# A change to a kernel

A Trainium2 kernel in Tile. Each change is traced through the code before it is run; then its result is given, and at the end why.

## The reference

~~~python
import numpy as np
def setup_inputs():
    batch, seq, hidden, n_heads = (16, 512, 768, 12)
    head_dim = hidden // n_heads
    return {'x': np.random.randn(batch, seq, hidden).astype(np.float32), 'weight': np.random.randn(hidden, hidden).astype(np.float32), 'cos': np.random.randn(seq, head_dim).astype(np.float32), 'sin': np.random.randn(seq, head_dim).astype(np.float32), 'n_heads': n_heads}
def reference(x: np.ndarray, weight: np.ndarray, cos: np.ndarray, sin: np.ndarray, n_heads: int) -> np.ndarray:
    batch, seq, hidden = x.shape
    head_dim = hidden // n_heads
    y = np.matmul(x, weight)
    y = y.reshape(batch, seq, n_heads, head_dim)
    y1, y2 = (y[..., :head_dim // 2].copy(), y[..., head_dim // 2:].copy())
    cos_exp = cos[np.newaxis, :, np.newaxis, :].copy()
    sin_exp = sin[np.newaxis, :, np.newaxis, :].copy()
    cos1, cos2 = (cos_exp[..., :head_dim // 2].copy(), cos_exp[..., head_dim // 2:].copy())
    sin1, sin2 = (sin_exp[..., :head_dim // 2].copy(), sin_exp[..., head_dim // 2:].copy())
    out1 = y1 * cos1 - y2 * sin1
    out2 = y2 * cos2 + y1 * sin2
    out = np.concatenate([out1, out2], axis=-1)
    return out.reshape(batch, seq, hidden).astype(np.float32)
import numpy as _np_drawn
_drawn = setup_inputs
def setup_inputs():
    _np_drawn.random.seed(54217700)
    return _drawn()
~~~

## The kernel

This version passes the check below.

~~~python
from contextlib import ExitStack
import numpy as np
import concourse.bass as bass
import concourse.tile as tile
from concourse import mybir
from concourse.bass import ds, ts
from concourse._compat import with_exitstack
FP32 = mybir.dt.float32
FP16 = mybir.dt.float16
MULT = mybir.AluOpType.mult
ADD = mybir.AluOpType.add
@with_exitstack
def kernel_body(
    ctx: ExitStack,
    tc: tile.TileContext,
    x: bass.AP,
    weight: bass.AP,
    cos: bass.AP,
    sin: bass.AP,
    n_heads: int,
    out: bass.AP,
):
    nc = tc.nc
    P = nc.NUM_PARTITIONS
    B, S, H = x.shape
    NH = int(n_heads)
    D = H // NH
    HD = D // 2
    R = 32
    NQ = P // R
    NT = H // (2 * P)
    SB = S // P
    NP = B * SB // 2
    CHUNKS = [(t, e) for t in range(NT) for e in range(2)]
    AHEAD = 7
    ALONE = 4
    BLOCKS = (8, 11, 14, 17, 20, 22, 24, 26, 28, 30)
    def where(n, s):
        return 2 * (n // SB) + s, n % SB
    konst = ctx.enter_context(tc.tile_pool(name="konst", bufs=1))
    ident = konst.tile([P, P], FP16)
    cold = konst.tile([P, 512], FP16)
    sin_sb = konst.tile([P, SB, D], FP32)
    csn = konst.tile([P, 2, SB, D], FP32)
    w_raw = konst.tile([P, NT, 2, H], FP32)
    w_sb = konst.tile([P, NT, 2, H], FP16)
    xpool = ctx.enter_context(tc.tile_pool(name="xpool", bufs=8))
    bpool = ctx.enter_context(tc.tile_pool(name="bpool", bufs=2))
    cpool = ctx.enter_context(tc.tile_pool(name="cpool", bufs=6))
    tpool = ctx.enter_context(tc.tile_pool(name="tpool", bufs=11))
    rpool = ctx.enter_context(tc.tile_pool(name="rpool", bufs=3))
    opool = ctx.enter_context(tc.tile_pool(name="opool", bufs=6))
    pt_pool = ctx.enter_context(tc.tile_pool(name="pt", bufs=2, space=bass.MemoryType.PSUM))
    py_pool = ctx.enter_context(tc.tile_pool(name="py", bufs=2, space=bass.MemoryType.PSUM))
    cold_ps = pt_pool.tile([P, 512], FP32, tag="pt", name="cold_ps")
    xss, x16, xTT, psys, tqs, ovs = {}, {}, {}, {}, {}, {}
    def copy(eng, o, i_):
        if eng is nc.scalar:
            eng.copy(out=o, in_=i_)
        else:
            eng.tensor_copy(out=o, in_=i_)
    def load(n, s):
        b, r = where(n, s)
        xss[n, s] = xpool.tile([P, H], FP32, tag="xs", name="xs")
        nc.sync.dma_start(
            out=xss[n, s], in_=x[b].rearrange("(p r) h -> r p h", r=SB)[r]
        )
    def load_pair(n):
        if n >= NP:
            return
        if n not in BLOCKS:
            load(n, 0)
            load(n, 1)
            return
        b, r = where(n, 0)
        xb = bpool.tile([P, 2, H], FP32, tag="xb", name="xb")
        src = x[b : b + 2].rearrange("b (j a r) (q k) -> r q a (b j) k", r=SB, a=R, q=NQ)
        dst = xb.rearrange("p s (j k) -> p (s j) k", j=NQ)
        for q in (0, 2, 1, 3):
            nc.sync.dma_start(out=dst[ts(q, R)], in_=src[r, q])
        xss[n, 0], xss[n, 1] = xb[:, 0], xb[:, 1]
    wv = weight.rearrange("(p t e) n -> t e p n", t=NT, e=2)
    def load_w(t, e):
        nc.sync.dma_start(out=w_raw[:, t, e], in_=wv[t, e])
    def cast_w(t, e):
        nc.vector.tensor_copy(out=w_sb[:, t, e], in_=w_raw[:, t, e])
    def cast(n, s, eng):
        xc = cpool.tile([P, H], FP16, tag="xc", name="xc")
        x16[n, s] = xc
        src = xss.pop((n, s))
        if n in BLOCKS:
            src = src.rearrange("p (j a t e) -> p t (j a) e", j=NQ, t=NT, e=2)
        else:
            src = src.rearrange("p (m t e) -> p t m e", t=NT, e=2)
        copy(eng, xc.rearrange("p (t m e) -> p t m e", t=NT, e=2), src)
    def transpose(n, s, eng):
        xc = x16.pop((n, s)).rearrange("p (t m e) -> p t e m", t=NT, e=2)
        pt = pt_pool.tile([P, NT, 2, P], FP16, tag="pt", name="pt")
        for t, e in CHUNKS:
            nc.tensor.transpose(pt[:, t, e, :], xc[:, t, e, :], ident)
        xT = tpool.tile([P, NT, 2, P], FP16, tag="xT", name="xT")
        copy(eng, xT, pt)
        xTT[n, s] = xT
    def transpose_blocks(n, s):
        xT = tpool.tile([P, NT, P, 2], FP16, tag="xT", name="xT")
        nc.vector.transpose(
            out=xT.bitcast(FP32).rearrange("p t m e -> p (t m e)"),
            in_=x16.pop((n, s)).bitcast(FP32),
        )
        xTT[n, s] = xT.rearrange("p t m e -> p t e m")
    def psum(n, s):
        if n < NP - ALONE:
            if n not in psys:
                psys[n] = py_pool.tile([P, 3, 512], FP32, tag="psy", name="psy")
                if n < 2:
                    nc.tensor.matmul(
                        psys[n][:, 1], cold[:, 0:P], cold, start=True, stop=False
                    )
            cut = 512 if s == 0 else 256
            return [
                (psys[n][:, s, ds(s * 256, cut)], 0, cut, n < 2 and s == 1),
                (psys[n][:, s + 1, 0 : H - cut], cut, H, n < 2 and s == 0),
            ]
        if (n, s) not in psys:
            if (2 * (n - NP + ALONE) + s) % 3 == 1:
                psys[n, s] = [
                    pt_pool.tile([P, 512], FP32, tag="pt", name="psz") for _ in (0, 1)
                ]
            else:
                ps = py_pool.tile([P, 3, 512], FP32, tag="psy", name="psy")
                psys[n, s] = [ps[:, 0], ps[:, 1]]
        lo, hi = psys[n, s]
        return [(lo, 0, 512, False), (hi[:, 0 : H - 512], 512, H, False)]
    def mm(n, s, t, e):
        for ps, lo, hi, joined in psum(n, s):
            nc.tensor.matmul(
                ps,
                xTT[n, s][:, t, e, :],
                w_sb[:, t, e, lo:hi],
                start=((t, e) == CHUNKS[0] and not joined),
                stop=((t, e) == CHUNKS[-1] and not (joined and s == 0)),
            )
    def rope(n, c0, c1, ps):
        r = n % SB
        nh = (c1 - c0) // D
        if n not in tqs:
            tqs[n] = rpool.tile([P, 2, 2 * H], FP32, tag="tq", name="tq")
            ovs[n] = opool.tile([P, 2 * H], FP32, tag="ov", name="ov")
        nc.vector.tensor_tensor(
            out=tqs[n][:, :, c0:c1].rearrange("p j (h d) -> p j h d", d=D),
            in0=ps.rearrange("p (h d) -> p h d", d=D)
            .unsqueeze(1).broadcast_to((P, 2, nh, D)),
            in1=csn[:, :, r, :].unsqueeze(2).broadcast_to((P, 2, nh, D)),
            op=MULT,
        )
    def add(n, c0, c1, eng):
        w = c1 - c0
        tq = tqs[n][:, :, ds(c0, w)]
        eng.tensor_tensor(
            out=ovs[n][:, ds(c0, w)].rearrange("p (h t d) -> p h t d", t=2, d=HD),
            in0=tq[:, 0].rearrange("p (h t d) -> p h t d", t=2, d=HD),
            in1=tq[:, 1].rearrange("p (h t d) -> p h t d", t=2, d=HD)[:, :, ::-1, :],
            op=ADD,
        )
    def rope_pair(n, step=2 * H):
        ps = psys[n].rearrange("p b n -> p (b n)")
        for c in range(0, 2 * H, step):
            rope(n, c, c + step, ps[:, ds(c, step)])
            add(n, c, c + step, nc.gpsimd)
    def rope_alone(n, s):
        for ps, lo, hi, _ in psum(n, s):
            rope(n, s * H + lo, s * H + hi, ps)
    def rope_last(n, s):
        (ps, _, cut, _), (pz, _, _, _) = psum(n, s)
        c0, c1, c2 = s * H, s * H + cut, (s + 1) * H
        rope(n, c1, c2, pz)
        add(n, c1, c2, nc.gpsimd)
        nh = cut // D
        q = tqs[n][:, 1, c0:c1]
        ph = ps.rearrange("p (h d) -> p h d", d=D)
        for o, j in ((q.rearrange("p (h d) -> p h d", d=D), 1), (ph, 0)):
            nc.vector.tensor_tensor(
                out=o, in0=ph, op=MULT,
                in1=csn[:, j, n % SB, :].unsqueeze(1).broadcast_to((P, nh, D)),
            )
        nc.vector.tensor_tensor(
            out=ovs[n][:, c0:c1].rearrange("p (h t d) -> p h t d", t=2, d=HD),
            in0=ps.rearrange("p (h t d) -> p h t d", t=2, d=HD),
            in1=q.rearrange("p (h t d) -> p h t d", t=2, d=HD)[:, :, ::-1, :],
            op=ADD,
        )
        store(n, nc.sync, c0, c1)
        store(n, nc.scalar, c1, c2)
    def store(n, eng, c0=0, c1=2 * H):
        b, r = where(n, 0)
        dst = out.rearrange("b (p r) h -> r p b h", r=SB)[r, :, b : b + 2]
        src = ovs[n].rearrange("p (b h) -> p b h", b=2)
        if c1 - c0 < 2 * H:
            s = c0 // H
            dst = dst[:, s, c0 - s * H : c1 - s * H]
            src = src[:, s, c0 - s * H : c1 - s * H]
        eng.dma_start(out=dst, in_=src)
    def warm(k):
        for _ in range(k):
            nc.tensor.matmul(cold_ps, cold[:, 0:P], cold, start=True, stop=True)
    ctx.enter_context(tc.manual_schedule())
    id_dram = nc.inline_tensor(np.eye(P, dtype=np.float16), name="identity")
    nc.vector.memset(cold, 0.0)
    nc.scalar.dma_start(out=ident, in_=id_dram.ap())
    for n in (0, 1):
        load_pair(n)
    for t, e in CHUNKS:
        load_w(t, e)
    nc.sync.dma_start(out=csn[:, 0], in_=cos.rearrange("(p r) d -> p r d", r=SB))
    nc.sync.dma_start(out=sin_sb, in_=sin.rearrange("(p r) d -> p r d", r=SB))
    for n in range(2, AHEAD):
        load_pair(n)
    done = {"cast": 4, "turn": 4}
    def upto(what, k):
        k += min(6, max(0, k - 31) // 4)
        while done[what] < min(k, 2 * NP):
            n, s = divmod(done[what], 2)
            done[what] += 1
            if what == "cast":
                cast(n, s, nc.scalar)
            elif n in BLOCKS:
                transpose_blocks(n, s)
            else:
                transpose(n, s, nc.scalar)
    warm(10)
    cast(0, 0, nc.vector)
    cast(0, 1, nc.scalar)
    transpose(0, 0, nc.vector)
    warm(2)
    transpose(0, 1, nc.scalar)
    cast(1, 0, nc.vector)
    cast(1, 1, nc.scalar)
    warm(2)
    transpose(1, 0, nc.vector)
    warm(2)
    transpose(1, 1, nc.scalar)
    for k, c in enumerate(CHUNKS):
        cast_w(*c)
        mm(0, 0, *c)
        mm(0, 1, *c)
        if k > 0:
            mm(1, 0, *CHUNKS[k - 1])
    nc.vector.tensor_copy(out=csn[:, 1, :, 0:HD], in_=sin_sb[:, :, HD:D])
    nc.vector.tensor_scalar_mul(
        out=csn[:, 1, :, HD:D], in0=sin_sb[:, :, 0:HD], scalar1=-1.0
    )
    rope_pair(0)
    upto("cast", 6)
    mm(1, 0, *CHUNKS[-1])
    upto("turn", 5)
    for c in CHUNKS:
        mm(1, 1, *c)
    upto("cast", 7)
    upto("turn", 6)
    upto("cast", 8)
    rope_pair(1)
    for n in range(2, NP):
        load_pair(n + AHEAD - 2)
        for s in (0, 1):
            for c in CHUNKS:
                mm(n, s, *c)
            upto("turn", 2 * n + s + 3)
            upto("cast", 2 * n + s + 5)
            if n >= NP - ALONE:
                if (n, s) != (NP - 1, 1):
                    rope_alone(n, s)
                    add(n, s * H, (s + 1) * H, nc.gpsimd)
                    store(n, nc.scalar, s * H, (s + 1) * H)
        if n < NP - ALONE:
            if n >= 3:
                store(n - 3, nc.scalar)
            rope_pair(n, H if n == NP - ALONE - 1 else 2 * H)
        if n == NP - ALONE - 1:
            for m in (n - 2, n - 1, n):
                store(m, nc.scalar)
    rope_last(NP - 1, 1)
_INS = ['x', 'weight', 'cos', 'sin', 'n_heads']
_OUTS = [((16, 512, 768), 'float32')]
_NUMBERS = {'n_heads': 12}
def kernel(**inputs):
    import numpy as _np
    import concourse.bacc as _bacc
    import concourse.tile as _tile
    from concourse import mybir as _mybir
    from concourse.bass_utils import run_bass_kernel_spmd as _run
    nc = _bacc.Bacc("TRN2", target_bir_lowering=False, num_devices=1)
    arrays, args = {}, []
    for name in _INS:
        if name in _NUMBERS:
            args.append(_NUMBERS[name])
            continue
        a = _np.ascontiguousarray(inputs[name])
        if a.dtype.kind in "iu":
            a = a.astype(_np.int64)
        arrays[f"in_{name}_dram"] = a
        args.append(nc.dram_tensor(f"in_{name}_dram", a.shape, _mybir.dt.from_np(a.dtype), kind="ExternalInput").ap())
    for i, (shape, dtype) in enumerate(_OUTS):
        dt = _mybir.dt.from_np(_np.dtype(dtype))
        args.append(nc.dram_tensor(f"out_{i}_dram", shape, dt, kind="ExternalOutput").ap())
    with _tile.TileContext(nc) as tc:
        kernel_body(tc, *args)
    r = _run(nc, [arrays], core_ids=[0])
    got = tuple(r.results[0][f"out_{i}_dram"] for i in range(len(_OUTS)))
    return got[0]
~~~

## The check

Each version is built for the chip and then run in the instruction-level simulator with its race detector on. The run must end, and the outputs must be finite and agree with the reference within bounds. A version can fail by a data race, a semaphore race, a deadlock, NaN or inf, wrong values, a read of memory that it has not written, or a refusal by the build. The simulator fills memory that was never written with NaN and refuses most reads of bytes that still belong to an earlier tile. Tile gives a tile its slot at its first write; tiles of one tag take their slots in the order in which the code first writes them, while other ready work may be reordered; a deadlock over slots is found when the kernel is built. The race detector takes semaphore waits and drains, with what follows from them, as order. Queue order serves between TensorE's matmuls and transposes, except in the row-tile case below; on another engine it does not order a compute instruction's write after an earlier compute instruction's read, whatever the distance. It also counts as data races, when nothing orders them, two engines on one PSUM bank and 32-partition quadrant, reads included; two matmuls from different row tiles of one tiling mode into one bank and quadrant; and two Pool instructions in which different Q7 cores both read or both write the same 16 partitions, the cores being counted from each operand's start partition. A wait on an engine's compute instruction covers its earlier compute instructions. Most reads of SBUF or PSUM bytes last written under another tensor's name are refused, padding included.

## Change 1, to the kernel above

~~~diff
--- before.py
+++ after.py
@@ -34,7 +34,7 @@
     CHUNKS = [(t, e) for t in range(NT) for e in range(2)]
     AHEAD = 7
     ALONE = 4
-    BLOCKS = (8, 11, 14, 17, 20, 22, 24, 26, 28, 30)
+    BLOCKS = range(7, NP - 2, 2)
     def where(n, s):
         return 2 * (n // SB) + s, n % SB
     konst = ctx.enter_context(tc.tile_pool(name="konst", bufs=1))
@@ -66,19 +66,18 @@
             out=xss[n, s], in_=x[b].rearrange("(p r) h -> r p h", r=SB)[r]
         )
     def load_pair(n):
-        if n >= NP:
-            return
-        if n not in BLOCKS:
-            load(n, 0)
-            load(n, 1)
-            return
+        for s in (0, 1):
+            if n < NP and n not in BLOCKS:
+                load(n, s)
+    def load_quarters(n, quarters):
         b, r = where(n, 0)
-        xb = bpool.tile([P, 2, H], FP32, tag="xb", name="xb")
+        if quarters[0] == 0:
+            xss[n] = bpool.tile([P, 2, H], FP32, tag="xb", name="xb")
+            xss[n, 0], xss[n, 1] = xss[n][:, 0], xss[n][:, 1]
         src = x[b : b + 2].rearrange("b (j a r) (q k) -> r q a (b j) k", r=SB, a=R, q=NQ)
-        dst = xb.rearrange("p s (j k) -> p (s j) k", j=NQ)
-        for q in (0, 2, 1, 3):
-            nc.sync.dma_start(out=dst[ts(q, R)], in_=src[r, q])
-        xss[n, 0], xss[n, 1] = xb[:, 0], xb[:, 1]
+        dst = xss[n].rearrange("p s (j k) -> p (s j) k", j=NQ)
+        for q in quarters:
+            nc.scalar.dma_start(out=dst[ts(q, R)], in_=src[r, q])
     wv = weight.rearrange("(p t e) n -> t e p n", t=NT, e=2)
     def load_w(t, e):
         nc.sync.dma_start(out=w_raw[:, t, e], in_=wv[t, e])
@@ -216,8 +215,10 @@
     for n in range(2, AHEAD):
         load_pair(n)
     done = {"cast": 4, "turn": 4}
+    def goal(k):
+        return k + min(6, max(0, k - 31) // 4)
     def upto(what, k):
-        k += min(6, max(0, k - 31) // 4)
+        k = goal(k)
         while done[what] < min(k, 2 * NP):
             n, s = divmod(done[what], 2)
             done[what] += 1
@@ -227,6 +228,8 @@
                 transpose_blocks(n, s)
             else:
                 transpose(n, s, nc.scalar)
+    def cast_in(m):
+        return next(n for n in range(NP) if goal(2 * n + 6) > 2 * m)
     warm(10)
     cast(0, 0, nc.vector)
     cast(0, 1, nc.scalar)
@@ -271,13 +274,16 @@
                     rope_alone(n, s)
                     add(n, s * H, (s + 1) * H, nc.gpsimd)
                     store(n, nc.scalar, s * H, (s + 1) * H)
+        for m in BLOCKS:
+            for lead, quarters in ((3, (0, 2)), (2, (1, 3))):
+                if n == cast_in(m) - lead:
+                    load_quarters(m, quarters)
         if n < NP - ALONE:
-            if n >= 3:
-                store(n - 3, nc.scalar)
+            store(n - 2, nc.sync)
             rope_pair(n, H if n == NP - ALONE - 1 else 2 * H)
         if n == NP - ALONE - 1:
-            for m in (n - 2, n - 1, n):
-                store(m, nc.scalar)
+            for m in (n - 1, n):
+                store(m, nc.sync)
     rope_last(NP - 1, 1)
 _INS = ['x', 'weight', 'cos', 'sin', 'n_heads']
 _OUTS = [((16, 512, 768), 'float32')]
~~~

### Trace

1. The diff, in its order.
 - `BLOCKS = range(7, NP - 2, 2)`: with NP = 16·4/2 = 32 the block pairs become 7, 9, …, 29, twelve of them. This moves tiles between tag `xs` (8 slots) and tag `xb` (2 slots).
 - `load_pair` now skips block pairs. The new `load_quarters` makes the `xb` tile when its first quarter is 0 and issues two DMAs per call on `nc.scalar`, where the old ones were on `nc.sync`.
 - `goal` is factored out of `upto`, and `cast_in(m)` is new.
 - The main loop calls `load_quarters` after both `s` trips, at `cast_in(m) - 3` and `cast_in(m) - 2`.
 - Stores of pairs 0 to 27 move to `nc.sync`, with lag 2 where it was 3. The tail stores become `(n - 1, n)`.

2. Is every new name set before use? `xss[n]` has an int key and `xss[n, 0]` a tuple key, so they do not collide. Lead 3 with quarters (0, 2) comes one trip before lead 2 with (1, 3), and `quarters[0] == 0` makes the tile on the first. `cast` pops only the tuple keys. Four quarters of 32 partitions fill all 128 partitions of `xb`, with `dst[ts(q, R)]` as before, so no byte is left unwritten. Each operand is a plain fp32 copy from an ACT queue, which is HWDGE and needs no cast. Legal.

3. Where do the loads fall? `goal(k) = k + min(6, max(0, k-31)//4)`, and trip n ends with `upto("cast", 2n + 6)`.
 - m=7: goal(16) = 16 > 14, so `cast_in` is 5 and the loads are in trips 2 and 3.
 - m=9: cast_in 7, loads 4 and 5. m=11: 9, loads 6 and 7. m=13: 11, loads 8 and 9. m=15: goal(32) = 32 > 30, so 13, loads 10 and 11.
 - m=17: goal(34) = 34 fails and goal(36) = 37 passes, so 15, loads 12 and 13.
 - m=19: goal(36) = 37 fails and goal(38) = 39 passes, so 16, loads 13 and 14.
 - m=21: goal(40) = 42 fails and goal(42) = 44 passes, so 18, loads 15 and 16.
 - m=23: goal(42) = 44 fails and goal(44) = 47 passes, so 19, loads 16 and 17.
 - m=25: goal(46) = 49 fails and goal(48) = 52 passes, so 21, loads 18 and 19.
 - m=27: goal(50) = 54 fails and goal(52) = 57 passes, so 23, loads 20 and 21.
 - m=29: goal(52) = 57 fails and goal(54) = 59 passes, so 24, loads 21 and 22.
 Every load is written before its cast, so the data dependency exists.

4. Is an `xb` slot free when the next tile needs it? With `bufs=2`, the first DMA of m takes the slot of m−4, so it must follow both casts of m−4. The second cast has index 2(m−4)+1. Those casts run on `nc.scalar` (`cast(n, s, nc.scalar)`), and so do the DMA issues.
 - m=11, trip 6: index 15, done in trip 5 (goal 16).
 - m=13, trip 8: index 19, done in trip 7. m=15, trip 10: index 23, trip 9. m=17, trip 12: index 27, trip 11.
 - m=19, trip 13: index 31. goal(32) = 32 reaches it in trip 13, and the loads are written after both `s` trips, so it is before them.
 - m=21, trip 15: index 35. goal(36) = 37 reaches it in the same trip.
 - m=23, trip 16: index 39 is (19, 1). Trip 16 ends with `upto("cast", 38)` and goal(38) = 38 + 7//4 = 39, so `done["cast"]` is 39 and the last cast made is index 38, (19, 0). Index 39 is not yet cast. Trip 17, s = 0, calls `upto("cast", 39)`: goal(39) = 39 + 8//4 = 41, and there (19, 1) is cast.

5. What does that order do? The tiles of tag `xb` are 7, 9, …, 19, 21, 23. At the end of trip 16, 19 and 21 hold the two slots (21 was first written in trip 15). `load_quarters(23, (0, 2))` therefore needs the release of 19, which depends on cast (19, 1). The DMA issue sits on the ACT instruction stream ahead of that cast. The Trainium skill says a DMA engine does not wait on semaphores: the issuing sequencer waits before dispatch. So ACT waits for an ACT instruction behind it, and no other engine performs that cast.

6. Can the order be mended by scheduling? `ctx.enter_context(tc.manual_schedule())` is in force. What it does inside is not printed; its name and the hand-interleaved order point to the written order being kept per engine. The first loads bear on this: pairs 0 to 6 need 14 `xs` tiles in 8 slots, and pairs 4 to 6 are written before the first cast in the code. That is harmless because those DMAs wait on `nc.sync` while the casts run on other engines. It shows that a release written later is not itself refused, only a circle. On `nc.scalar` the circle closes. If ready ACT work were pulled forward past the blocked DMA, (19, 1) could go first, so this is the remaining doubt.

7. The remaining block loads: m=25, trip 18, index 43, goal(42) = 44, reached. m=27, trip 20, index 47, goal(46) = 49, reached. m=29, trip 21, index 51, goal(48) = 52, reached. Only m=23 misses, by one cast, because goal(38) is odd.

8. Does the sync queue close a circle of its own? Pair n+5 is loaded at the head of trip n. Pair 8 (trip 3) takes the slots of pair 3, cast before the loop. Pair 10 (trip 5) takes those of pair 4, index 9, cast in trip 2. Later even pairs take those of the pair eight back. Pair 31 is loaded at the head of trip 26, and its cast index 62 comes with goal(57) = 63 in that trip. `store(n - 2, nc.sync)` waits for Pool adds of a pair whose `rope_pair` was written two trips before. With 6 `ov` slots, pair n needs the store of n−6, written four trips before. No circle.

9. Are all outputs stored? Trips 2 to 27 store pairs 0 to 25, and trip 27 then stores 26 and 27. Pairs 28 to 31 use `rope_alone` and `rope_last`, unchanged. Complete, no double store.

10. PSUM use, matmul flags and the vector block transposes keep their forms; only which pairs take them changes. The layout in `load_quarters` is the old one, so the values would hold.

11. Weighing: one fault was found, the `xb` tile of pair 23, whose slot is freed by a cast written after it on the same engine. With the written order kept it is certain, and it would be met at build as a slot deadlock. The forecast is a deadlock; the doubt is whether the scheduler may move the cast ahead.

Verdict before the run: it deadlocks (chance of passing: 17 in 100).

### Result

The version deadlocked.

~~~text
DeadlockException: Deadlock detected!
Tile xb_1053 (needed by I-1054, InstDMACopy from kernel.py::80) is waiting for a slot of tag 'xb' (without tag= or offset=, a tile's tag is its name) of pool 'bpool' (bufs=2); all of that tag's slots are held by xb_1001, xb_900.
If the tiles on a line above must be live at the same time, raise bufs= for their tag or give some of them another tag.
  line 311, in kernel: with _tile.TileContext(nc) as tc:
~~~

## Trying a fix

Steps 4 and 5 found it: `xb_1053`, wanted by I-1054, is pair 23's tile, so `xb_1001` and `xb_900` are likely pairs 21 and 19. A repair can free that DMA from cast (19, 1); a third slot does so for every block pair alike.

~~~diff
--- before.py
+++ after.py
@@ -46,5 +46,5 @@
     w_sb = konst.tile([P, NT, 2, H], FP16)
     xpool = ctx.enter_context(tc.tile_pool(name="xpool", bufs=8))
-    bpool = ctx.enter_context(tc.tile_pool(name="bpool", bufs=2))
+    bpool = ctx.enter_context(tc.tile_pool(name="bpool", bufs=3))
     cpool = ctx.enter_context(tc.tile_pool(name="cpool", bufs=6))
     tpool = ctx.enter_context(tc.tile_pool(name="tpool", bufs=11))
~~~

With three slots, pair m takes the slot of m-6. Pair 23, first loaded in trip 16, then waits for pair 17, whose casts 34 and 35 are written in trip 15; no other block pair waits on a later cast. The slot adds 6144 bytes per partition, to about 174848 in all, below roughly 208 KiB. Stores and `xs` loads on `nc.sync` wait only on earlier written work inside the loop. A hidden second fault is the small remaining risk. Chance of passing: 93 in 100.

The patched version passed the check.

The run confirms that a third `xb` slot removes the circle; the patched version was not run on a chip. The patch cures the fault and adds no order. It keeps every line of change 1 and gives up 6144 bytes per partition. By the code, writing pair 23's first load at lead 2, in trip 17 after cast (19, 1), would also break the circle with two slots; no run tested that.

## Why change 1 failed

An engine that waits for a pool slot cannot be freed by an instruction queued behind the wait on that same engine. Here it applies because the written order was kept on ACT, with the load ahead of the cast; that a semaphore wait sits on the issuing sequencer is what the Trainium skill's DMA page says. Before the change the block loads stood on `nc.sync`, which could wait while ACT went on to cast. What `manual_schedule()` does inside is not printed.

On a chip. The build stops while the instructions are being ordered, so no program exists and nothing reaches a chip.

The trace in hindsight. The forecast of a deadlock was right. Steps 4 and 5 decided it and hold.

Step 8 is false in one place: "Later even pairs take those of the pair eight back". Pair 12 takes the slots of pair 5, seven back; from pair 14 to pair 30 it is eight. The conclusion, no circle on the sync queue, stands.

Step 6 left a doubt over the unprinted inside of `manual_schedule()`. The result settles it for this version: the cast was not pulled ahead of the load. No second fault was named, and the patched version passed, so none was hidden from the check.

To carry over. When DMA loads move onto the engine whose later instructions free their pool slots, and the written order is kept on that engine, check for each tile, with the real loop numbers, that every reader of the slot's earlier tile that runs on that engine, and every instruction of that engine that a reader elsewhere waits for, is written before the tile's first load. One miss by a single cast, here for one of twelve pairs, is enough.
